# A change to a kernel

A Trainium2 kernel in raw Bass. Each change is traced through the code before it is run; then its result is given, and at the end why.

## The inputs

From the reference program:

~~~python
D_MODEL = 1024
BATCH = 1
SEQ = 512
DEPTH = 2
N_MIXERS = 2
N_META = 16
N_HEADS = 8
HEAD_DIM = D_MODEL // (2 * N_HEADS)
V_DIM = 2 * HEAD_DIM
CONV_WIDTH = 3
CONV_GROUPS = 8
D_FF = 4 * D_MODEL
Q_BLOCK = 128
RMS_EPS = 1e-6
N_ATTN_LAYERS = (DEPTH + 1) // 2
N_CONV_LAYERS = DEPTH // 2
DEPTH_2 = 1
CHUNK = 64
D_MIX = D_MODEL
D_POOL = D_MIX // 2
POOL_WINDOWS = (2, 4, 8, 16)
N_POOL_GROUPS = len(POOL_WINDOWS)
POOL_GROUP = D_POOL // N_POOL_GROUPS
D_RWKV = D_MIX - D_POOL
RWKV_HEAD = 64
N_RWKV_HEADS = D_RWKV // RWKV_HEAD
DECAY_LORA = 64
AAA_LORA = 64
D_SHIFT = 3 * D_RWKV + DECAY_LORA + AAA_LORA
D_IN = 2 * D_POOL + D_SHIFT + D_RWKV
NORM_EPS = 1e-6
GN_EPS = 64e-5
_drawn_inputs = setup_inputs
def setup_inputs(seed=0):
    out = dict(first_inputs(seed))
    for name, value in second_inputs(seed + 1).items():
        if name != "x":
            out[name + "_2"] = value
    return out
def setup_inputs(seed=0):
    import zlib
    import numpy as np
    out = dict(_drawn_inputs(seed))
    spreads = {}
    factors = {'pool_scale_2': 7.931,
     'a0_2': 6.386,
     'k_k_2': 21.71,
     'k_a_2': 3.415,
     'gn_gain_2': 6.109,
     'gn_bias_2': 28.195}
    for name, (base, spread) in spreads.items():
        noise = np.random.default_rng([zlib.crc32(name.encode()), seed]).standard_normal(out[name].shape)
        drawn = base * np.exp(spread * noise) if base else spread * noise
        out[name] = __import__('jax').numpy.asarray(drawn.astype(out[name].dtype))
    for name, factor in factors.items():
        out[name] = (out[name] * factor).astype(out[name].dtype)
    return out
~~~

## The kernel

This version passes the check below. Parts that the changes do not touch are left out, as marked.

~~~python
from contextlib import ExitStack
import math
import numpy as np
import concourse.bass as bass
from concourse import mybir
F32 = mybir.dt.float32
F32R = mybir.dt.float32r
ACT = mybir.ActivationFunctionType
ALU = mybir.AluOpType
P = 128
D = 1024
KT = D // P
META, SEQ = 16, 512
TOK = META + SEQ
# ... lines 15 to 23 left out
SPLIT = META + SEQ // 2
BANK = 512
# ... lines 26 to 29 left out
V_A0, V_KK, V_KA, V_RK, V_GG, V_GB, V_FG = (V_W0 + 4 * i for i in range(1, 8))
V_END = V_FG + 8
C_IDENT, C_ONES, C_DIST = 0, P, 2 * P
C_BLK = C_DIST + TOK
C_MDL, C_MR, C_ME, C_MD = C_BLK + P, C_BLK + 2 * P, C_BLK + 2 * P + 64, C_BLK + 3 * P
C_RESET = C_MD + 64
C_PFIX = C_RESET + SEQ
C_END = C_PFIX + 4 * 16
HD = 64
CH = 64
SUB = 16
NCH = SEQ // CH
PAIRS = 4
GN_EPS = 64e-5
DECAY = math.exp(-0.5)
POOL_W = (2, 4, 8, 16)
PAD = 16
OPEN = 6
LEAD = 4
O2_TILES = [(o, k) for o in range(LEAD) for k in range(KT - 2)] + [(o, KT - 2) for o in range(LEAD)]
O2_TILES += [(o, k) for o in range(LEAD, OPEN + 1) for k in range(KT - 1)] + [(o, KT - 1) for o in range(OPEN + 1)]
O2_TILES += [(KT - 1, k) for k in range(KT)]
O2_EARLY = OPEN * (KT - 1)
def where(cols):
    a, b = cols
    off = BANK - SPLIT
    return [(a, SPLIT, a + off, BANK), (SPLIT, b, BANK, b + off)], slice(a + off, b + off)
def part(cols, half=None):
    return where(cols)[0] if half is None else [where(cols)[0][half]]
# ... lines 59 to 64 left out
def block_slice(cols):
    p = block_part(cols)
    return slice(p[0][2], p[-1][3])
def tokens(cols, half=None, off=0):
    p = part(cols, half)
    return slice(p[0][0] - off, p[-1][1] - off)
# ... lines 71 to 92 left out
def program(nc, xT, vecs, consts, mats, weights, out):
    NBLK = weights.shape[0]
    with ExitStack() as whole:
# ... lines 96 to 101 left out
        con = sb("con", [P, C_END])
# ... lines 103 to 105 left out
        sq = sb("sq", [P, 2, TOK])
        acc = sb("acc", [P, TOK])
        rms = sb("rms", [P, TOK])
        rstd = sb("rstd", [P, 2, TOK])
        t1 = sb("t1", [P, 2, TOK])
        eps_t = sb("eps_t", [P, 2])
# ... lines 112 to 139 left out
        with ExitStack() as mlp:
            ah.append(sb("ah1", [P, KT, NW], F32R, mlp))
            al.append(sb("al1", [P, KT, NW], F32R, mlp))
# ... lines 143 to 146 left out
        with ExitStack() as tri:
            def mats_of(name, *shape):
                return sb(name, [P, *(shape or (NCH, CH))], F32, tri)
# ... lines 150 to 157 left out
        x2h = sb("x2h", [P, KT, SEQ], F32R, second)
        x2l = sb("x2l", [P, KT, SEQ], F32R, second)
        sg, av, cs, Gp, Gt, Gi, k2 = (sb(n, [P, SEQ], F32, second) for n in ("sg", "av", "cs", "Gp", "Gt", "Gi", "k2"))
        kn, tw = acc[:, 0:SEQ], con[0:HD, C_DIST:C_DIST + SEQ]
        z = sb("z", [P, 13, 1 + SEQ], F32, second)
        zu = sb("zu", [P, 4, PAD + SEQ], F32, second)
        gate = sb("gate", [P, 8, SEQ], F32, second)
        BK = sb("BK", [P, PAIRS, NCH, 2, CH], F32, second)
        bonus = sb("bonus", [P, PAIRS, SEQ], F32, second)
        g_end = sb("g_end", [P, PAIRS, NCH], F32, second)
        Sg = sb("Sg", [P, CH], F32, second)
        ET, B8 = (b.rearrange("p (c t) -> p c t", t=CH) for b in (k2[:], z[:, 0, 1:]))
        second.close()
        sgs, avs = (sg[:], sq[:, 1, 0:SEQ]), (av[:], sq[:, 0, 0:SEQ])
# ... lines 172 to 177 stand in the diff
        PV = whole.enter_context(nc.psum_tensor("PV", [P, BANK], F32))
        vec2_loaded = sem("vec2_loaded"); dist_loaded = sem("dist_loaded"); odd_ready = sem("odd_ready")
        vec_loaded = sem("vec_loaded"); con_loaded = sem("con_loaded")
        con2_loaded = sem("con2_loaded"); mat_loaded = sem("mat_loaded")
        h_loaded = [sem(f"h_loaded{k}") for k in range(KT)]
        w_loaded = [sem(f"w_loaded{i}") for i in range(2)]
# ... lines 184 to 207 left out
        def S(name):
            if name not in sems:
                sems[name] = sem(name)
            return sems[name]
        def bank(n):
            return (G[0][:, 0:BANK], G[0][:, BANK:], G[1][:, 0:BANK], G[1][:, BANK:], ST[:, 0:BANK], ST[:, BANK:],
                    PO[:], PV[:])[n]
# ... lines 215 to 218 left out
        def col(v, p):
            return vec[:, v + p:v + p + 1]
        HALF = [slice(0, 4), slice(4, 8)]
        ROW = [slice(0, HD), slice(HD, P)]
        B_IN2, B_O2 = 192, 217
        ident = con[:, C_IDENT:C_IDENT + P]
        ones = con[:, C_ONES:C_ONES + P]
        def gain(layer, n, k):
            if layer == 2:
                return col(V_N2, k)
# ... lines 229 to 246 left out
        def squared_tile(c, j, s4):
            return sq[:, s4 % 2] if c == 0 and j in (2, 3) else t1[:, s4 % 2]
# ... lines 249 to 271 left out
            h = HEADS - 1 if s == TURNS - 1 else (s - 7) // 3
            return h if (s % 3 == 1 and 0 <= h < HEADS - 1) or s == TURNS - 1 else None
        Z_SLOT = [0] + [i + p for p in range(PAIRS) for i in (1, 5, 9)]
        def feature_step(j):
            p, i = divmod(j - 2, 5)
# ... lines 277 to 289 stand in the diff
            steps = [(system_, 0, *t) for t in START]
            for p in range(PAIRS):
# ... lines 292 to 298 stand in the diff
                            steps.append((system_, p + 1, *starts[word]))
                    else:
# ... lines 301 to 316 stand in the diff
        system_, tail_, mix_, out_ = range(4)
        STEPS, ENDS = woven()
        def alpha(p, x, c):
            return z[ROW[x], 1 + p, 1 + CH * c:1 + CH * c + CH]
        def rcv(p, x, c):
            return z[ROW[x], 5 + p, 1 + CH * c:1 + CH * c + CH]
        def state(p, c):
            return z[:, 9 + p, 1 + CH * c:1 + CH * c + CH]
        block = whole.enter_context(nc.Block())
        @block.sync
        def _(sp):
            def load_rows(k):
                sp.dma_start(hres[:, k], xT[k * P:(k + 1) * P, :]).then_inc(h_loaded[k], 16)
            def load_first(b):
                sp.dma_start(raw[:, b], weights[b]).then_inc(w_loaded[b], 16)
            sp.dma_start(vec[:, 0:V_SUBLN], vecs[:, 0:V_SUBLN]).then_inc(vec_loaded, 16)
            load_rows(0)
            load_first(0)
            sp.dma_start(con[:, 0:C_DIST], consts[:, 0:C_DIST]).then_inc(con_loaded, 16)
# ... lines 336 to 338 left out
            sp.dma_start(vec[:, V_SUBLN:], vecs[:, V_SUBLN:]).then_inc(vec2_loaded, 16)
            sp.dma_start(con[:, C_DIST:C_BLK], consts[:, C_DIST:C_BLK]).then_inc(dist_loaded, 16)
            sp.dma_start(con[:, C_BLK:], consts[:, C_BLK:]).then_inc(con2_loaded, 16)
            sp.dma_start(mat[:], mats).then_inc(mat_loaded, 16)
            def load(b, j, s):
                if isinstance(b, int) and b < 2:
                    return
                sp.wait_ge(lo_ready, b - 1)
                src = weights[b] if isinstance(b, int) else weights[bass.ds(b, 1)].rearrange("b p n -> p (b n)")
                sp.dma_start(raw[:, s % 2], src).then_inc(w_loaded[s % 2], 16)
            blocks(sp, 0, NBLK, load)
            for k in LAST_ORDER:
                if k in BESIDE:
                    sp.wait_ge(S("beside_ready"), BESIDE.index(k) + 1)
                else:
                    sp.wait_ge(S("out_ready"), ALONE.index(k) + 1)
                sp.dma_start(out[k * P:(k + 1) * P, :], hres[:, k, META:]).then_inc(stored, 16)
            sp.wait_ge(stored, 16 * KT)
        @block.gpsimd
        def _(pool):
# ... lines 359 to 373 left out
            pool.wait_ge(S("BK_ready"), 4 * PAIRS)
# ... lines 375 to 404 left out
        def _(act):
            def split(b, s):
                if isinstance(b, int):
                    if b >= NBLK:
                        return
                    act.wait_ge(w_loaded[s % 2], 16 * (b // 2 + 1))
                    if b >= 4:
                        act.wait_ge(block_done, b - 3)
                nc.scalar.activation(whi[:, s], raw[:, s % 2], ACT.Copy).then_inc(hi_ready, 1)
            def step(b0, n, evac=None):
                def body(b, j, s):
                    if isinstance(b, int):
                        split(b + HELD, s)
                    else:
# ... lines 419 to 421 left out
                        nc.scalar.activation(whi[:, s], raw[:, s % 2], ACT.Copy).then_inc(hi_ready, 1)
# ... lines 423 to 425 left out
            def stat_root(s, cols, half=None):
# ... lines 427 to 433 left out
                nc.scalar.activation(rms[:, tokens(cols, half)], ST[:, pieces[0][2]:pieces[-1][3]], ACT.Sqrt,
                                     scale=1.0 / D if s % 2 else 1.0 / (32 * D), bias=eps_t[:, 0:1])\
                    .then_inc(rms_ready, 1)
            def sums_copied(s, cols, half):
                act.wait_ge(sq_used, sq_base(s) + KT * (half + 1))
                (_, _, p0, p1), = part(cols, half)
                nc.scalar.activation(t1[:, half, 0:p1 - p0], ST[:, p0:p1], ACT.Copy).then_inc(sums_out, 1)
            def post_squares(b0, i, cols, layer, n):
# ... lines 442 to 450 left out
                def half_square_of(j, half):
# ... lines 452 to 459 left out
                    nc.scalar.activation(sq[:, j % 2, c], m[:, j, c], ACT.Square).then_inc(psq_ready, 1)
                def input_row(k, half):
                    if k < KT:
# ... lines 463 to 465 left out
                        nc.scalar.activation(hi, hres[:, k, c], ACT.Copy, scale=gain(layer, n, k)).then_inc(x_hi, 1)
# ... lines 467 to 526 left out
            for k in range(KT):
                act.wait_ge(h_loaded[k], 16)
                nc.scalar.activation(xh[:, k], hres[:, k], ACT.Copy, scale=gain(0, 0, k)).then_inc(x_hi, 1)
# ... lines 530 to 535 left out
            nc.scalar.activation(t1[:, 0], ST[:, where(ALL)[1]], ACT.Copy).then_inc(sums_out, 1)
# ... lines 537 to 541 left out
            def turned_weights(t):
# ... lines 543 to 550 left out
                nc.scalar.activation(aT[0:META, t % 2, 0, 0:rows], mb[0:META, m0:m0 + rows], ACT.Copy).then_inc(at_copied, 1)
# ... lines 552 to 564 left out
            def exponentials(n):
                rows, w = queries(n % 5)[1], span(n % 5)
                for c in range(2):
# ... lines 568 to 570 left out
                    nc.scalar.activation(prob[0:rows, n % 2, c, 0:w], negs[0:rows, n % 2, c, 0:w], ACT.Exp, scale=-1.0,
                                         bias=nmax[0:rows, c, n:n + 1], accum_out=den[0:rows, c, n:n + 1])\
                        .then_inc(prob_ready, 1)
            def head_high(h):
                act.wait_ge(ot_ready, h + 1)
                nc.scalar.activation(ah[0][:, h, :], ST[:, where(NEED)[1]], ACT.Copy, scale=gsub[:, 0:1]).then_inc(a_hi, 1)
# ... lines 577 to 581 left out
            for s in range(TURNS):
                prev, cur = tiles(s - 1), tiles(s)
                if cur and s % 3 == 0:
# ... lines 585 to 590 left out
                    nc.scalar.activation(vtok[0:META, h % 2, 0, :], G[1][0:META, 0:P], ACT.Copy).then_inc(v_copied, 1)
# ... lines 592 to 628 left out
            for j in range(KT):
# ... lines 630 to 633 left out
                nc.scalar.activation(ah[1][:, j, 0:SEQ], m[:, j, 2:2 + SEQ], ACT.Copy).then_inc(a_hi, 1)
            post_squares(B_CO, 2, OUT, 1, 2)
            mlp(1, OUT, 3, (2, 0))
            for j in range(25):
                split(B_IN2 + j + HELD, (B_IN2 + j) % 4)
                p, i = feature_step(j)
                if j == 1:
                    act.wait_ge(S("shifted"), 1)
                    nc.scalar.activation(tw[:], z[0:HD, 0, 1:], ACT.Tanh).then_inc(S("tanh_ready"), 1)
                if i == 0:
# ... lines 644 to 646 left out
                    nc.scalar.activation(sgs[p % 2], bank(4), ACT.Sigmoid, bias=col(V_W0, p)).then_inc(S("sg_ready"), 1)
                    act.wait_ge(S("aa_ready"), p + 1)
                    nc.scalar.activation(avs[p % 2], bank(5), ACT.Sigmoid, bias=col(V_A0, p)).then_inc(S("av_ready"), 1)
# ... lines 650 to 652 left out
                    nc.scalar.activation(kn[:], z[:, 1 + p, 1:], ACT.Square, scale=col(V_KK, p)).then_inc(S("ksq_ready"), 1)
                if i == 1:
                    act.wait_ge(S("knorm_sum"), p + 1)
                    nc.scalar.activation(kn[:], bank(6), ACT.Sqrt).then_inc(S("kn_ready"), 1)
                    act.wait_ge(S("cp_ready"), p + 1)
                    nc.scalar.activation(Gt[:], cs[:], ACT.Exp, scale=-DECAY).then_inc(S("Gt_ready"), 1)
                    nc.scalar.activation(Gi[:], cs[:], ACT.Exp, scale=DECAY).then_inc(S("Gi_ready"), 1)
                    nc.scalar.activation(Gp[:], Gp[:], ACT.Exp, scale=-DECAY).then_inc(S("Gp_ready"), 1)
                for n in {20: range(4), 21: (4,), 22: (5,), 23: (6,), 24: (7,)}.get(j, ()):
                    act.wait_ge(tile_out, B_IN2 + 18 + n)
                    nc.scalar.activation(gate[:, n], gate[:, n], ACT.Silu).then_inc(S("gate_ready"), 1)
            def copy_out(need, n, done, dst, src):
                act.wait_ge(S(need), n)
                nc.scalar.activation(dst, src, ACT.Copy).then_inc(S(done), 1)
            def system(p, name, g):
                n2 = 2 * p + g + 1
                if name == "turn":
                    act.wait_ge(S("rv_turned"), p + 1)
                    for x in range(2):
                        nc.scalar.activation(UV[p % 2][x][ROW[1 - x]], chunks(bank(0))[ROW[1 - x]], ACT.Copy)\
# ... lines 673 to 690 left out
                    copy_out("q_ready", p + 1, "q_out", BK[:, p, :, 0, :], chunks(bank(4)))
                elif name == "pt":
                    copy_out("pt_ready", p + 1, "pt_out", BK[:, p, :, 1, :], chunks(bank(5)))
            def tail(p, name, c):
                if name == "y":
                    copy_out("y_ready", p + 1, "yt_out", gn_y, bank(7))
# ... lines 697 to 705 stand in the diff
                    act.wait_ge(S("ya_ready"), k + 1)
                else:
                    act.wait_ge(S("yb_ready"), k - 3)
                src = zu[:, k, PAD:] if k < 4 else z[:, 1 + k, 1:]
                nc.scalar.activation(x2h[:, k, :], src, ACT.Copy).then_inc(x_hi, 1)
            for steps in (STEPS, ENDS):
                for kind, n, name, g in steps:
                    if kind == system_:
                        system(n, name, g)
                        if n == PAIRS - 1 and name in ("z2", "q", "pt"):
                            last_high({"z2": g, "q": 2, "pt": 3}[name])
                    elif kind == tail_:
                        tail(n, name, g)
# ... lines 719 to 725 stand in the diff
                        split(b, b % 4)
            last_high(KT - 1)
            for j in range(KT):
                act.wait_ge(tile_out, B_O2 + j + 1)
                if j >= 2:
                    act.wait_ge(psq_added, POST_ADD * 4 + j - 1)
                nc.scalar.activation(sq[:, j % 2, 0:SEQ], hres[:, j, META:], ACT.Square).then_inc(psq_ready, 1)
                if j - 1 in BESIDE:
                    nc.scalar.activation(hres[:, j - 1, META:], hres[:, j - 1, META:], ACT.Copy, scale=col(V_FG, j - 1))\
                        .then_inc(S("rstd_copied"), 1)
            act.wait_ge(post_sum, 9)
            nc.scalar.activation(rms[:, 0:4], G[0][:, 0:4], ACT.Sqrt, scale=1.0 / D, bias=eps_t[:, 0:1]).then_inc(rms_ready, 1)
            act.wait_ge(S("rstd_spread"), 2)
            nc.scalar.activation(t1[:, 0, 0:SEQ], G[1][:, 0:BANK], ACT.Copy).then_inc(S("rstd_copied"), 1)
        @block.vector
        def _(dve):
            def stat_recip(s, cols, half=None):
                c = tokens(cols, half)
                dve.wait_ge(rms_ready, stat_count(s, half))
                nc.vector.reciprocal(rstd[:, s % 2, c], rms[:, c]).then_inc(rstd_ready, 1)
# ... lines 746 to 752 left out
            def add_square(i, j, cols, half=None):
                c = tokens(cols, half, cols[0])
                dve.wait_ge(psq_ready, POST_SQ * i + half_square(j, half))
                if j == 0:
                    nc.vector.tensor_copy(acc[:, c], sq[:, 0, c]).then_inc(psq_added, 1)
                else:
                    dve.wait_ge(psq_added, POST_ADD * i + half_added(j, half) - 1)
                    nc.vector.tensor_tensor(acc[:, c], acc[:, c], sq[:, j % 2, c], ALU.add).then_inc(psq_added, 1)
            def tile_to_m(j, acc_of, c, pos, before, count):
# ... lines 762 to 764 left out
                else:
                    dve.wait_ge(tile_out, j + (before + 1))
                    nc.vector.tensor_tensor(mt, acc_of[:, pos], mt, ALU.add).then_inc(count, 1)
            def out_tiles(b0, cols, before):
                def body(b, j, s):
                    dve.wait_ge(block_done, b + 1)
                    tile_to_m(j, G[s % 2], slice(0, cols[1] - cols[0]), block_slice(cols), before, tile_out)
# ... lines 772 to 776 left out
            def last_tiles(i, b0, cols, before, norm, pre):
# ... lines 778 to 884 left out
            nc.vector.memset(eps_t[:, 0:1], EPS).then_inc(oss_set, 1)
            nc.vector.memset(eps_t[:, 1:2], GN_EPS).then_inc(oss_set, 1)
# ... lines 887 to 901 left out
            for a in range(2):
                nc.vector.tensor_tensor_reduce(lamt[:, a, :], lam[:, a, 0, :], lam[:, a, 1, :], 1.0, 0.0, ALU.mult,
                                               ALU.add, lamd[:, a:a + 1]).then_inc(lam_prod, 1)
# ... lines 905 to 909 left out
            def scale_heads(h):
                hs = slice(5 * h, 5 * h + 5)
                dve.wait_ge(orms_ready, h + 1)
                nc.vector.reciprocal(orstd[:, hs], orms[:, hs]).then_inc(orstd_ready, 1)
# ... lines 914 to 921 left out
            def differences(t):
# ... lines 923 to 925 left out
                nc.vector.reciprocal(rden[0:rows, :, t:t + 1], den[0:rows, :, t:t + 1]).then_inc(coef_step, 1)
# ... lines 927 to 930 left out
                nc.vector.scalar_tensor_tensor(prob[0:rows, t % 2, 1, 0:w], prob[0:rows, t % 2, 1, 0:w],
                                               coef[0:rows, t:t + 1], prob[0:rows, t % 2, 0, 0:w],
                                               ALU.mult, ALU.add).then_inc(a_done, 1)
# ... lines 934 to 937 left out
            for s in range(TURNS):
# ... lines 939 to 946 left out
                for n in cur:
                    h, i = divmod(n, 5)
                    q0, rows = queries(i)
# ... lines 950 to 990 left out
            for j in range(KT):
# ... lines 992 to 999 left out
                nc.vector.tensor_scalar(y, gated[:, 0:SEQ], taps[0], None, ALU.mult).then_inc(conv_step, 1)
# ... lines 1001 to 1005 left out
                nc.vector.tensor_tensor(y, y, own[:, 2:2 + SEQ], ALU.mult).then_inc(conv_step, 1)
# ... lines 1007 to 1026 left out
            for j in range(25):
# ... lines 1028 to 1030 left out
                if 1 <= j <= 13:
# ... lines 1032 to 1039 left out
                    nc.vector.scalar_tensor_tensor(zi[:, 1:], t1[:, i % 2, PAD:], col(V_MU, Z_SLOT[i]), zi[:, 1:], ALU.mult,
                                                   ALU.add).then_inc(S("shifted"), 1)
                p, i = feature_step(j)
                if i == 2 and p or j == 4 + 5 * PAIRS:
                    q = (j - 4) // 5 - 1
                    dve.wait_ge(S("bonus_sum"), q + 1)
                    nc.vector.tensor_tensor(bonus[:, q], bank(7), z[:, 9 + q, 1:], ALU.mult).then_inc(S("bonus_ready"), 1)
# ... lines 1047 to 1049 left out
                if i == 1:
# ... lines 1051 to 1061 left out
                    nc.vector.scalar_tensor_tensor(k2[:], sgs[p % 2], 1.0, zk, ALU.add, ALU.mult).then_inc(S("k2_ready"), 1)
                elif i == 2:
# ... lines 1064 to 1066 left out
                    nc.vector.reciprocal(kn[:], kn[:]).then_inc(S("kr_ready"), 1)
# ... lines 1068 to 1080 left out
                elif i == 4:
                    nc.vector.tensor_copy(g_end[:, p], chunks(Gt[:])[:, :, CH - 1]).then_inc(S("end_ready"), 1)
# ... lines 1083 to 1091 left out
            def mask(c0):
                return con[:, c0:c0 + CH].unsqueeze(1).to_broadcast([P, 4, CH])
            def system(p, name, k):
                n2 = 2 * p + k + 1
                def add_out(need, dst, base, based, done):
                    dve.wait_ge(S(need), n2)
                    dve.wait_ge(S(based), n2)
                    nc.vector.tensor_tensor(dst, chunks(bank(4 + k)[:, 0:4 * CH]), base[:, HALF[k]], ALU.add)\
                        .then_inc(S(done), 1)
                if name == "gram":
                    dve.wait_ge(S("gram_ready"), n2)
                    for x in range(2):
                        r = ROW[x]
# ... lines 1105 to 1115 left out
                elif name == "turn":
                    dve.wait_ge(S("gram_out"), 12 * (p + 1))
                    for x in range(2):
                        r = ROW[x]
                        eye = con[r, C_IDENT + HD * x:C_IDENT + HD * x + HD].unsqueeze(1).to_broadcast([HD, NCH, CH])
                        nc.vector.tensor_tensor(Ya[r], DL[x][r], eye, ALU.add).then_inc(S("y1_out"), 1)
# ... lines 1122 to 1133 left out
                    add_out("z3_ready", Ya[:, HALF[k]], Yb, "y4_out", "z3_out")
            def tail(p, name, c):
                U = UV[p % 2]
                if name == "u":
                    if c == 0:
                        dve.wait_ge(S("q_out"), p + 1)
# ... lines 1140 to 1149 stand in the diff
                            .then_inc(S("u_out"), 1)
                elif name == "s":
                    end = g_end[:, p, c:c + 1]
                    dve.wait_ge(S("s_ready"), (NCH - 1) * p + c + 1)
                    if c == 0:
                        nc.vector.tensor_scalar(state(p, 1), bank(6)[:, CH:2 * CH], end, None, ALU.mult)\
                            .then_inc(S("s_out"), 1)
                    else:
                        dve.wait_ge(S("sg_out"), (NCH - 2) * p + c)
                        nc.vector.scalar_tensor_tensor(state(p, c + 1), bank(6)[:, CH:2 * CH], end, Sg[:], ALU.mult, ALU.add)\
# ... lines 1160 to 1186 stand in the diff
                nc.vector.tensor_tensor(x2l[:, k, :], src, x2h[:, k, :].bitcast(F32), ALU.subtract)\
                    .then_inc(x_ready, 1)
            for steps in (STEPS, ENDS):
                for kind, n, name, g in steps:
                    if kind == system_:
                        system(n, name, g)
                        if n == PAIRS - 1 and name == "q":
                            last_low(0)
                            last_low(1)
                        elif n == PAIRS - 1 and name == "pt":
                            last_low(3)
                    elif kind == tail_:
# ... lines 1199 to 1208 stand in the diff
                        dve.wait_ge(S("gate_ready"), n + 1)
                        nc.vector.scalar_tensor_tensor(zu[:, n, PAD:], bank(6 + n % 2), col(V_POOL, n), gate[:, n], ALU.mult,
                                                       ALU.mult).then_inc(S("ya_ready"), 1)
            last_low(KT - 1)
            for j in range(KT):
                if j < OPEN:
# ... lines 1215 to 1217 left out
                nc.vector.tensor_tensor(hres[:, j, META:], bank(j), hres[:, j, META:], ALU.add).then_inc(tile_out, 1)
# ... lines 1219 to 1221 left out
            nc.vector.reciprocal(rstd[:, 1, 0:4], rms[:, 0:4]).then_inc(rstd_ready, 1)
            dve.wait_ge(S("rstd_spread"), 1)
            for k in ALONE:
                nc.vector.scalar_tensor_tensor(hres[:, k, META:], hres[:, k, META:], col(V_FG, k), G[0][:, BANK:], ALU.mult,
                                               ALU.mult).then_inc(S("out_ready"), 1)
        @block.tensor
        def _(pe):
# ... lines 1229 to 1250 left out
            def post_stat(s, cols, half=None):
# ... lines 1252 to 1259 left out
                for t0, t1_, p0, p1 in part(cols, half):
                    last = nc.tensor.matmul(ST[:, p0:p1], ones, sq[:, 1, t0 - off:t1_ - off], start=False, stop=True,
# ... lines 1262 to 1394 left out
            def scores(n):
                h, i = divmod(n, 5)
                q0, rows = queries(i)
# ... lines 1398 to 1407 left out
                split = BANK - score_start(i)
# ... lines 1409 to 1442 left out
            def turn_values(h):
# ... lines 1444 to 1448 left out
                nc.tensor.transpose(G[1][0:META, 0:P], vT[:, h % 2, 0:META], ident).then_inc(v_turned, 1)
            def turn_head(h, s):
                pe.wait_ge(osc_ready, 5 * (h + 1))
                pe.wait_ge(negs_ready, 10 * HEADS if s == TURNS - 1 else 2 * tiles(s)[0])
                for i in range(5):
                    q0, rows = queries(i)
# ... lines 1455 to 1461 left out
            def quarter(s, i):
                ks = range(2 * i, 2 * i + 2)
# ... lines 1464 to 1476 left out
            def heads_out(j, ks):
                pe.wait_ge(a_ready, ks[-1] + 1)
# ... lines 1479 to 1580 left out
            blk = con[:, C_BLK:C_BLK + P]
            pe.wait_ge(con2_loaded, 16)
            pe.wait_ge(mat_loaded, 16)
            def mm(out_, lhsT, rhs, start=True, stop=True):
                return nc.tensor.matmul(out_, lhsT, rhs, start=start, stop=stop)
            for j in range(25):
# ... lines 1587 to 1597 left out
                if i == 0:
# ... lines 1599 to 1604 left out
                    mm(bank(4), mat[0:HD, ps], tw[:]).then_inc(S("ww_ready"), 1)
                    mm(bank(5), mat[HD:P, ps], z[HD:P, 0, 1:]).then_inc(S("aa_ready"), 1)
                elif i == 1:
# ... lines 1608 to 1610 left out
                    mm(bank(6), blk, kn[:]).then_inc(S("knorm_sum"), 1)
                if i == 1 and p or j == 3 + 5 * PAIRS:
# ... lines 1613 to 1616 left out
                    mm(bank(7), blk, sgs[q % 2]).then_inc(S("bonus_sum"), 1)
# ... lines 1618 to 1632 left out
            def system(p, name, g):
# ... lines 1634 to 1638 left out
                if name == "gram":
                    if p == 0 and g == 0:
                        pe.wait_ge(S("BK_ready"), 4 * PAIRS)
# ... lines 1642 to 1650 left out
                elif name == "lm":
                    if p:
                        pe.wait_ge(S(("q_out", "pt_out")[g]), p)
                    both(at4(4), al, lambda x, c: BK[ROW[x], p, c, x, :], g).then_inc(S("lm_ready"), 1)
                elif name == "turn":
                    pe.wait_ge(S("gram_out"), 12 * p + 12)
                    pe.wait_ge(S("bonus_ready"), PAIRS)
# ... lines 1658 to 1664 left out
                elif name == "D2":
                    if p == 0 and g == 0:
                        pe.wait_ge(S("bonus_ready"), PAIRS)
# ... lines 1668 to 1700 left out
                elif name == "td":
                    pe.wait_ge(S("bk_out"), 2 * p + 1)
                    pe.wait_ge(S("y4_out"), n2)
                    for c in range(4 * g, 4 * g + 4):
                        for x in range(2):
                            t = mm(at4(4)(x, c), of(Yb)(x, c), eye(x, c))
                        for x in range(2):
                            w = mm(at8(0)(x, c), LakT(x, c), UV[p % 2][x][ROW[1 - x], c, :])
# ... lines 1709 to 1729 left out
            def from_state(p, c):
                for x in range(2):
                    mm(at8(7)(x, c), state(p, c)[ROW[x]], rcv(p, x, c), stop=False)
            def from_chunk(p, c):
                for x in range(2):
                    last = mm(at8(7)(x, c), UV[p % 2][x][:, c, :], MR[p % 2][x][:, c, :], start=c == 0)
                return last
            def tail(p, name, c):
                U = UV[p % 2]
                if name == "u" and c:
                    if c == 1:
                        pe.wait_ge(S("pt_out"), p + 1)
                    pe.wait_ge(S("s_out"), (NCH - 1) * p + c)
                    for x in range(2):
                        last = mm(bank(6)[ROW[x], 0:CH], BK[ROW[x], p, c, 1, :], state(p, c)[ROW[x]])
                    last.then_inc(S("u_ready"), 1)
                    from_state(p, c)
                elif name == "s":
                    if p == 0 and c == 0:
                        pe.wait_ge(S("ya_ready"), 3)
                    pe.wait_ge(S("u_out"), 2 * (NCH * p + c + 1))
                    for x in range(2):
                        last = mm(bank(6)[ROW[x], CH:2 * CH], BKt[p % 2][x][:, c, :], U[x][:, c, :])
                    last.then_inc(S("s_ready"), 1)
                    if c == 0:
# ... lines 1755 to 1771 stand in the diff
                    pe.wait_ge(lo_ready, B_O2 + i // KT + 1)
                if o == 0:
                    pe.wait_ge(x_ready, x_base(5) + k + 1)
                if (o, k) == (0, 0):
                    pe.wait_ge(S("q_out"), PAIRS)
# ... lines 1777 to 1782 stand in the diff
                if i % KT == KT - 1:
                    last.then_inc(block_done, 1)
                elif k == KT - 1:
                    last.then_inc(S("sum_ready"), 1)
            for steps in (STEPS, ENDS):
                for kind, n, name, g in steps:
                    if kind == system_:
                        system(n, name, g)
                    elif kind == tail_:
# ... lines 1792 to 1794 left out
                    else:
# ... lines 1796 to 1798 left out
                        mm(bank(6 + n % 2), mat[:, SEQ + P * n:SEQ + P * n + P], (Gt, Gi, cs, Gp)[n][:])\
                            .then_inc(S("mix_ready"), 1)
            for i in range(O2_EARLY, KT * KT):
                last_tile(i)
            pe.wait_ge(psq_added, POST_ADD * 4 + half_added(KT - 2, None))
            for t in range(4):
                mm(G[0][:, t:t + 1], acc[:, P * t:P * t + P], ones[:, 0:1], t == 0, False)
            pe.wait_ge(psq_ready, POST_SQ * 4 + half_square(KT - 1, None))
            for t in range(4):
                last = mm(G[0][:, t:t + 1], sq[:, 1, P * t:P * t + P], ones[:, 0:1], False, t == 3)
            last.then_inc(post_sum, 1)
            pe.wait_ge(rstd_ready, stat_count(9))
            for b in (1, 2):
                for t in range(4):
                    last = mm(bank(b)[:, P * t:P * t + P], rstd[:, 1, t:t + 1].to_broadcast([P, P]), ident)
# ... lines 1814 to 1819 left out
def kernel(**inputs):
# ... lines 1821 to 1826 left out
    mu = layout(a["shift_mu_2"])[:, [12, *range(4, 8), *range(0, 4), *range(8, 12)]]
    second = [layout(a[n]) for n in ("w0_2", "a0_2", "k_k_2", "k_a_2", "r_k_2", "gn_gain_2", "gn_bias_2", "final_gain_2")]
    vecs = np.ascontiguousarray(np.concatenate([layout(a["norm_g"]), layout(a["subln_g"]), conv, lam,
                                                layout(a["norm_gain_2"]), layout(a["pool_scale_2"]), mu, *second], axis=1))
    mats = np.concatenate([np.concatenate([a["w_up_2"][0], a["a_up_2"][0]], axis=0),
                           a["pool_w_2"][0].transpose(1, 0, 2).reshape(P, SEQ)], axis=1)
# ... lines 1833 to 1859 left out
    last = weight_blocks(a["w_out_2"][0])
    last = np.stack([last[o, :, k * P:k * P + P] for o, k in O2_TILES])
# ... lines 1862 to 1865 left out
    for name, v in (("xT", xT), ("vecs", vecs), ("consts", consts), ("mats", mats), ("weights", weights)):
        arrays[name + "_dram"] = v
        args.append(nc.dram_tensor(name + "_dram", v.shape, F32, kind="ExternalInput").ap())
    args.append(nc.dram_tensor("out_dram", (D, SEQ), F32, kind="ExternalOutput").ap())
# ... lines 1870 to 1872 left out
~~~

## The check

Each version is built for the chip and then run in the instruction-level simulator with its race detector on. The run must end, and the outputs must be finite and agree with the reference within bounds. A version can fail by a data race, a semaphore race, a deadlock, NaN or inf, wrong values, a read of memory that it has not written, or a refusal by the build. The simulator fills memory that was never written with NaN and refuses most reads of bytes that still belong to an earlier tile.

## Change 1, to the kernel above

~~~diff
--- before.py
+++ after.py
@@ -172,6 +172,7 @@
         at_ = sq[:, 0, 0:SEQ].rearrange("p (c t) -> p c t", t=CH)
         Wm = rstd[:, 1, 0:SEQ].rearrange("p (c t) -> p c t", t=CH)
         gn_y, gn_sd, gn_c = acc[:, 0:SEQ], rms[:, 0:SEQ], rstd[:, 0, 0:SEQ]
+        gn_root, gn_rstd = rms[:, SEQ:SEQ + 8], rms[:, SEQ + 8:SEQ + 16]
         G = [whole.enter_context(nc.psum_tensor(f"G{i}", [P, 2 * BANK], F32)) for i in range(2)]
         ST = whole.enter_context(nc.psum_tensor("ST", [P, 2 * BANK], F32))
         PO = whole.enter_context(nc.psum_tensor("PO", [P, BANK], F32))
@@ -277,13 +278,13 @@
             return (p, i) if j >= 2 and p < PAIRS else (None, None)
         START = [("gram", 0), ("gram", 1), ("lm", 0), ("lm", 1)]
         CHAIN = [("u", 0)] + [(n, c + d) for c in range(NCH - 1) for n, d in (("s", 0), ("u", 1))]
-        TAIL = CHAIN + [("y", 0), ("mu", 0), ("sq", 0), ("var", 0), ("sd", 0)] + [("norm", i) for i in range(7)]
+        NORM = ("y", "mu", "sq", "var", "sd", "rs", "sp", "gn", "bo", "ga")
+        TAIL = CHAIN + [(n, 0) for n in NORM]
         MIXES = {"ht1": 0, "z10": 1, "z11": 2, "z20": 3}
-        CLOSING = ("norm1", "norm2", "norm3")
-        LATE = ('norm4', 'norm5', 'norm6')
-        PERIOD = ("u0 D20 D21 D40 norm4 D41 s0 turn0 u1 norm5 D80 y20 D81 s1 norm6 y21 y30 u2 bk0 y31 s2 u3 "
-                  "y40 s3 u4 y41 td0 s4 td1 u5 ht0 s5 ht1 u6 z10 z11 s6 z20 z21 u7 z30 z31 y0 gram0 q0 mu0 "
-                  "sq0 gram1 lm0 pt0 var0 lm1 sd0 norm0 norm1 norm2 norm3").split()
+        LATE = ("gn0", "bo0", "ga0")
+        PERIOD = ("u0 gn0 D20 D21 s0 turn0 u1 bo0 D40 s1 y20 u2 D41 s2 y21 u3 D80 ga0 y30 D81 s3 y31 u4 bk0 s4 "
+                  "y40 u5 y41 td0 s5 td1 u6 ht0 s6 ht1 u7 z10 z11 y0 z20 z21 mu0 sq0 z30 z31 gram0 q0 var0 sd0 "
+                  "rs0 gram1 lm0 pt0 sp0 lm1").split()
         def woven():
             tails = {n + str(g): (n, g) for n, g in TAIL}
             starts = {n + str(g): (n, g) for n, g in START}
@@ -292,7 +293,7 @@
                 for word in PERIOD:
                     if word in tails:
                         q = p - 2 if word in LATE else p - 1
-                        if q >= 0 and not (p == PAIRS - 1 and word in CLOSING):
+                        if q >= 0:
                             steps.append((tail_, q, *tails[word]))
                     elif word in starts:
                         if p + 1 < PAIRS:
@@ -301,16 +302,16 @@
                         steps.append((system_, p, word[:-1], int(word[-1])))
                     if p == 0 and word in MIXES:
                         steps.append((mix_, MIXES[word], "mix", 0))
-            other = []
-            closing = {0: 1, 1: 2, 3: 3, 5: 4, 7: 5, 9: 6}
-            for i, t in enumerate(TAIL):
+            closing = {("u", 1): "bo", ("s", 1): "ga"}
+            other = [(tail_, PAIRS - 2, "gn", 0)]
+            for t in TAIL:
                 other.append((tail_, PAIRS - 1, *t))
-                if i in closing:
-                    other.append((tail_, PAIRS - 2, "norm", closing[i]))
+                if t in closing:
+                    other.append((tail_, PAIRS - 2, closing[t], 0))
             ends, n = [], 0
             for i, t in enumerate(other):
                 ends.append(t)
-                more = min(n + (4 if i == 0 else 1 if i < len(other) - 5 else 2), O2_EARLY)
+                more = min(n + (4 if i == 0 else 1 if i < len(other) - 11 else 2), O2_EARLY)
                 ends += [(out_, j, "out", 0) for j in range(n, more)]
                 n = more
             return steps, ends + [(out_, j, "out", 0) for j in range(n, O2_EARLY)]
@@ -697,9 +698,12 @@
                 elif name == "sq":
                     act.wait_ge(S("yc_ready"), p + 1)
                     nc.scalar.activation(gn_sd, gn_c, ACT.Square).then_inc(S("ysq_ready"), 1)
+                elif name == "u" and 0 < c < NCH - 1:
+                    act.wait_ge(S("s_out"), (NCH - 1) * p + c)
+                    nc.scalar.activation(Sg[:], state(p, c), ACT.Copy, scale=g_end[:, p, c:c + 1]).then_inc(S("sg_out"), 1)
                 elif name == "sd":
-                    act.wait_ge(S("var_ready"), p + 1)
-                    nc.scalar.activation(gn_sd, bank(7), ACT.Sqrt, scale=1.0 / HD, bias=eps_t[:, 1:2])\
+                    act.wait_ge(S("gn_sum"), 2 * p + 2)
+                    nc.scalar.activation(gn_root, bank(7)[:, 0:8], ACT.Sqrt, scale=1.0 / HD, bias=eps_t[:, 1:2])\
                         .then_inc(S("sd_ready"), 1)
             def last_high(k):
                 if k < 4:
@@ -719,7 +723,7 @@
                         if n == PAIRS - 2 and name == "sd":
                             last_high(4)
                             last_high(5)
-                        elif n == PAIRS - 2 and (name, g) == ("norm", 6):
+                        elif n == PAIRS - 2 and name == "ga":
                             last_high(6)
                     elif kind == out_ and n % KT == KT - 1:
                         b = B_O2 + n // KT + 4
@@ -1140,10 +1144,6 @@
                         for x in range(2):
                             nc.vector.tensor_copy(U[x][ROW[x], 0, :], BK[ROW[x], p, 0, 0, :]).then_inc(S("u_out"), 1)
                         return
-                    if c < NCH - 1:
-                        dve.wait_ge(S("s_out"), (NCH - 1) * p + c)
-                        nc.vector.tensor_scalar(Sg[:], state(p, c), g_end[:, p, c:c + 1], None, ALU.mult)\
-                            .then_inc(S("sg_out"), 1)
                     dve.wait_ge(S("u_ready"), (NCH - 1) * p + c)
                     for x in range(2):
                         nc.vector.tensor_tensor(U[x][ROW[x], c, :], bank(6)[ROW[x], 0:CH], BK[ROW[x], p, c, 0, :], ALU.add)\
@@ -1160,27 +1160,24 @@
                             .then_inc(S("s_out"), 1)
                 elif name == "mu":
                     dve.wait_ge(S("yt_out"), p + 1)
-                    dve.wait_ge(S("mu_ready"), p + 1)
+                    dve.wait_ge(S("gn_sum"), 2 * p + 1)
                     nc.vector.scalar_tensor_tensor(gn_c, bank(7), -1.0 / HD, gn_y, ALU.mult, ALU.add)\
                         .then_inc(S("yc_ready"), 1)
-                elif name == "norm":
-                    if c < 4:
-                        if c == 0:
-                            dve.wait_ge(S("sd_ready"), p + 1)
-                        q = slice(P * c, P * c + P)
-                        nc.vector.reciprocal(gn_y[:, q], gn_sd[:, q]).then_inc(S("rs_ready"), 1)
-                    elif c == 4:
-                        dve.wait_ge(S("rs_ready"), 4 * (p + 1))
-                        nc.vector.scalar_tensor_tensor(gn_c, gn_c, col(V_GG, p), gn_y, ALU.mult, ALU.mult)\
-                            .then_inc(S("yn_ready"), 1)
-                    elif c == 5:
-                        dve.wait_ge(S("yn_ready"), p + 1)
-                        nc.vector.scalar_tensor_tensor(gn_c, gn_c, col(V_GB, p), bonus[:, p], ALU.add, ALU.add)\
-                            .then_inc(S("yw_ready"), 1)
-                    else:
-                        dve.wait_ge(S("yw_ready"), p + 1)
-                        dve.wait_ge(S("gate_ready"), 5 + p)
-                        nc.vector.tensor_tensor(z[:, 5 + p, 1:], gn_c, gate[:, 4 + p], ALU.mult).then_inc(S("yb_ready"), 1)
+                elif name == "rs":
+                    dve.wait_ge(S("sd_ready"), p + 1)
+                    nc.vector.reciprocal(gn_rstd, gn_root).then_inc(S("rs_ready"), 1)
+                elif name == "gn":
+                    dve.wait_ge(S("gn_spread"), p + 1)
+                    nc.vector.scalar_tensor_tensor(gn_c, gn_c, col(V_GG, p), bank(7), ALU.mult, ALU.mult)\
+                        .then_inc(S("yn_ready"), 1)
+                elif name == "bo":
+                    dve.wait_ge(S("yn_ready"), p + 1)
+                    nc.vector.scalar_tensor_tensor(gn_c, gn_c, col(V_GB, p), bonus[:, p], ALU.add, ALU.add)\
+                        .then_inc(S("yw_ready"), 1)
+                elif name == "ga":
+                    dve.wait_ge(S("yw_ready"), p + 1)
+                    dve.wait_ge(S("gate_ready"), 5 + p)
+                    nc.vector.tensor_tensor(z[:, 5 + p, 1:], gn_c, gate[:, 4 + p], ALU.mult).then_inc(S("yb_ready"), 1)
             def last_low(k):
                 src = zu[:, k, PAD:] if k < 4 else z[:, 1 + k, 1:]
                 dve.wait_ge(x_hi, x_base(5) + k + 1)
@@ -1199,10 +1196,10 @@
                         tail(n, name, g)
                         if n == PAIRS - 2 and name == "mu":
                             last_low(2)
-                        elif n == PAIRS - 2 and (name, g) == ("norm", 0):
+                        elif n == PAIRS - 2 and name == "rs":
                             last_low(4)
                             last_low(5)
-                        elif n == PAIRS - 1 and (name, g) == ("u", 5):
+                        elif n == PAIRS - 1 and (name, g) == ("u", 2):
                             last_low(6)
                     elif kind == mix_:
                         dve.wait_ge(S("mix_ready"), n + 1)
@@ -1755,17 +1752,25 @@
                         if p == 0:
                             pe.wait_ge(S("ya_ready"), 4)
                         else:
-                            pe.wait_ge(S("sd_ready"), p)
+                            pe.wait_ge(S("yn_ready"), p)
                     from_chunk(p, c)
                 elif name == "y":
                     pe.wait_ge(S("u_out"), 2 * NCH * (p + 1))
                     from_chunk(p, NCH - 1).then_inc(S("y_ready"), 1)
                 elif name == "mu":
                     pe.wait_ge(S("yt_out"), p + 1)
-                    mm(bank(7), blk, gn_y).then_inc(S("mu_ready"), 1)
+                    mm(bank(7), blk, gn_y).then_inc(S("gn_sum"), 1)
                 elif name == "var":
                     pe.wait_ge(S("ysq_ready"), p + 1)
-                    mm(bank(7), blk, gn_sd).then_inc(S("var_ready"), 1)
+                    for t in range(4):
+                        last = mm(bank(7)[:, 2 * t:2 * t + 2], gn_sd[:, P * t:P * t + P], con[:, C_BLK:C_BLK + P:HD])
+                    last.then_inc(S("gn_sum"), 1)
+                elif name == "sp":
+                    pe.wait_ge(S("rs_ready"), p + 1)
+                    for t in range(4):
+                        rs = gn_rstd[:, 2 * t:2 * t + 2].unsqueeze(2).to_broadcast([P, 2, HD])
+                        last = mm(bank(7)[:, P * t:P * t + P], rs, ident)
+                    last.then_inc(S("gn_spread"), 1)
             def last_tile(i):
                 o, k = O2_TILES[i]
                 if i % KT == 0:
@@ -1777,6 +1782,8 @@
                     pe.wait_ge(S("pt_out"), PAIRS)
                 if (o, k) == (OPEN, 0):
                     pe.wait_ge(S("sd_ready"), PAIRS)
+                if (o, k) == (KT - 1, 0):
+                    pe.wait_ge(S("yn_ready"), PAIRS)
                 w, ws = (B_O2 + i // KT) % 4, slice(P * (i % KT), P * (i % KT) + P)
                 for q, (wt, xt) in enumerate(((whi, x2h), (whi, x2l), (wlo, x2h))):
                     last = mm(bank(o), wt[:, w, ws], xt[:, k, :], k == 0 and q == 0, k == KT - 1 and q == 2)
~~~

### Trace

1. The diff, hunk by hunk:
   - `gn_root`, `gn_rstd`: new names in `rms` columns 512:520 and 520:528.
   - `TAIL`, `LATE`, `PERIOD`: the seven `norm` steps become rs, sp, gn, bo, ga. The period is reordered.
   - `woven`: the `CLOSING` test goes; `closing` now hangs bo and ga on u1 and s1; the threshold becomes 11.
   - ACT tail: "u" now writes `Sg` (`sg_out`); "sd" reads bank 7 columns 0:8.
   - ACT loop: `last_high(6)` moves to "ga".
   - DVE "u": the `Sg` product is removed with its `s_out` wait. "mu" waits on `gn_sum`. rs, gn, bo and ga are new.
   - DVE loop: `last_low(4)` and `(5)` move to "rs", `last_low(6)` to u2. `last_low(2)` stays at "mu".
   - PE: "s" with c=0 waits `yn_ready`; mu and var increment `gn_sum`; var is four two-column matmuls; sp is new.
   - `last_tile`: a `yn_ready` wait for o = 7.

2. New slices. `rms` is [P, TOK] with TOK = 528, so 512:528 is inside it. `gn_sd` covers 0:512, so there is no overlap.

3. Arithmetic of var. lhsT is `gn_sd` (128 channels by 128 tokens), and rhs is `con[:, C_BLK:C_BLK + P:HD]`, block columns 0 and 64. The output is 128 tokens by 2 heads at columns 2t:2t+2, so t = 0..3 fills 0:8. Each matmul has start true. That clears only bits in the bank, and no later matmul adds onto the earlier columns, so the data stays.

4. Arithmetic of sp. lhsT is the [P, 2, HD] broadcast of the reciprocal and rhs is `ident`, so out[channel, token] is the root's reciprocal for that channel's head. Four outputs of 128 columns fill bank 7, 512 fp32. Whether the builder takes a three-dimensional lhsT is not shown; the Trainium skill describes operands as several step and count pairs, which leaves room for it.

5. Are accesses to bank 7 ordered? ACT copies y (`yt_out`), and PE mu waits for that. DVE mu waits `gn_sum` 2p+1 and raises `yc_ready`; ACT squares, `ysq_ready`; PE var writes. ACT sd waits 2p+2; DVE rs waits `sd_ready`; PE sp waits `rs_ready`; DVE gn waits `gn_spread`; and the next `from_chunk(p, 0)` waits `yn_ready` ≥ p. Every handover has a wait.

6. Can `gn_sum` be met by the wrong increment? Both increments come from PE, where matmuls complete in program order. For p = 0 they give 1 and 2, for p = 3 they give 7 and 8. Var(p) cannot start before DVE mu(p) has passed its wait, by `yc_ready` and `ysq_ready`. The counts are unambiguous.

7. `Sg` on ACT. At p = 0, c = 1, ACT waits `s_out` ≥ 1, raised when `state(p, 1)` is written. DVE s1 waits `sg_out` ≥ 1. At c = 6 it waits 6, and the last s step needs `sg_out` 6p+6; six u steps per pair (c = 1..6) supply that. Overwriting `Sg` for c+1 waits for `s_out` from s(c), the reader of the old value. The scale is a [P, 1] column as in `gain(...)`. Both directions are covered.

8. Reuse of the small buffers. `gn_root` at pair p is written after `gn_sum` 2p+2, which depends on DVE mu(p), later than rs(p-1). `gn_rstd` is rewritten after var(p), later on PE than sp(p-1). `gn_y` is rewritten by ACT after it has itself waited for `yc_ready` and `gn_sum` of pair p-1. These hold.

9. The reordering against the `last_high` and `last_low` hooks. Take period p = 3, where tail words outside `LATE` have q = 2 = PAIRS - 2. The old order was "… z20 z21 u7 z30 z31 y0 gram0 q0 mu0 sq0". The new order is "… z20 z21 mu0 sq0 z30 z31 gram0 q0 var0 sd0". So mu0 has moved in front of z30, z31 and q0.

10. ACT's hooks in that period: `last_high({"z2": g, "q": 2, "pt": 3}[name])`. z20 gives `last_high(0)`, z21 gives `last_high(1)`, and q0 gives `last_high(2)`. The third `x_hi` increment therefore comes only after ACT has passed system "q" for n = 3.

11. DVE's hook: `if n == PAIRS - 2 and name == "mu": last_low(2)`, unchanged. `last_low(2)` starts with `dve.wait_ge(x_hi, x_base(5) + k + 1)`, i.e. base + 3. When DVE stands there, ACT has supplied base + 2. Can ACT supply the third? ACT passes sq0, since `yc_ready` was raised before the hook, and then meets `copy_out("q_ready", p + 1, "q_out", BK[:, p, :, 0, :], chunks(bank(4)))`, needing PE's q for pair 3.

12. Can PE run q for pair 3 while DVE has not done z30 and z31? The PE lines for q are left out. The printed DVE line for z3 is `add_out("z3_ready", Ya[:, HALF[k]], Yb, "y4_out", "z3_out")`, and `add_out` reads `chunks(bank(4 + k)...)`. At k = 0 that is bank 4, the bank in which q's result lands. PE must hold q until DVE has emptied bank 4 of the z3 product; q, being next after the solve's last z step, also plausibly reads what z3 writes to `Ya`. In the passing version such a wait for `z3_out` is needed, and its DVE increment preceded the hook there.

13. The cycle: DVE at `last_low(2)` waits for `x_hi` base + 3; ACT waits for `q_ready` = 4; PE waits for the z3 output of pair 3; DVE would produce that at z30 and z31, which its queue holds behind `last_low(2)`. The Trainium skill gives the VectorE queue as strict FIFO, so nothing overtakes. In the old order z30, z31 and q0 all came before mu0, which kept the hook harmless.

14. Does a similar swap hurt sd0 and pt0? sd0 now precedes pt0, so ACT does `last_high` in order 2, 4, 5, 3. `last_low(4)` needs five increments, met when 5 is done. `last_low(5)` needs the sixth, from pt0; that asks for the PE's pt, whose DVE inputs precede rs0 as far as printed. `x_ready` would then count rows out of order as well (2 before 0 and 1), but that lies beyond the stop.

15. Weighing. The new norm chain, the `Sg` move and the small matmuls hold up. The stop at `last_low(2)` in the fourth period does not depend on timing, since it follows from fixed queue orders. If PE lacked the wait inferred in step 12, the outcome would instead be a race on bank 4, less likely because the base version passes. The forecast is a deadlock.

Verdict before the run: it deadlocks (chance of passing: 5 in 100).

### Result

The version was refused by the build.

~~~text
AssertionError: matmul: the stationary operand (lhsT) lowers to [[528, 128], [1, 2], [0, 64]], which must be a [K, M] pattern with exactly one free dimension (got 3 dims including the partition dim); slice or rearrange lhsT so its free dims merge (the compiler back end: "RHS AP can only have one free dimension")
  line 1224, in program: @block.tensor
  line 1799, in _: tail(n, name, g)
  line 1772, in tail: last = mm(bank(7)[:, P * t:P * t + P], rs, ident)
  line 1582, in mm: return nc.tensor.matmul(out_, lhsT, rhs, start=start, stop=stop)
~~~

## Trying a fix

The message says that lhsT lowers to [[528, 128], [1, 2], [0, 64]]: a row of 528, two heads at step 1, each repeated 64 times. Steps 1 and 0 cannot merge, and here the stationary operand takes one free dimension. The change's `rs = ...to_broadcast([P, 2, HD])` in "sp" sets it off. A repair can spread each head alone: one column repeated HD times, into partitions `ROW[x]`, covers the same 128 channels.

The refusal hides the stop of steps 11 to 13, and the swapped hooks also let `x_ready` count rows 4 and 5 before 3, while `last_tile` reads row 3 after four increments. Hooks bound to q and pt of the last pair restore row order on both engines and leave `PERIOD` as the change set it.

~~~diff
--- before.py
+++ after.py
@@ -719,10 +719,10 @@
                         if n == PAIRS - 1 and name in ("z2", "q", "pt"):
                             last_high({"z2": g, "q": 2, "pt": 3}[name])
+                            if name == "pt":
+                                last_high(4)
+                                last_high(5)
                     elif kind == tail_:
                         tail(n, name, g)
-                        if n == PAIRS - 2 and name == "sd":
-                            last_high(4)
-                            last_high(5)
-                        elif n == PAIRS - 2 and name == "ga":
+                        if n == PAIRS - 2 and name == "ga":
                             last_high(6)
                     elif kind == out_ and n % KT == KT - 1:
@@ -1191,14 +1191,12 @@
                             last_low(0)
                             last_low(1)
+                            last_low(2)
                         elif n == PAIRS - 1 and name == "pt":
                             last_low(3)
+                            last_low(4)
+                            last_low(5)
                     elif kind == tail_:
                         tail(n, name, g)
-                        if n == PAIRS - 2 and name == "mu":
-                            last_low(2)
-                        elif n == PAIRS - 2 and name == "rs":
-                            last_low(4)
-                            last_low(5)
-                        elif n == PAIRS - 1 and (name, g) == ("u", 2):
+                        if n == PAIRS - 1 and (name, g) == ("u", 2):
                             last_low(6)
                     elif kind == mix_:
@@ -1769,6 +1767,7 @@
                     pe.wait_ge(S("rs_ready"), p + 1)
                     for t in range(4):
-                        rs = gn_rstd[:, 2 * t:2 * t + 2].unsqueeze(2).to_broadcast([P, 2, HD])
-                        last = mm(bank(7)[:, P * t:P * t + P], rs, ident)
+                        for x in range(2):
+                            rs = gn_rstd[:, 2 * t + x:2 * t + x + 1].to_broadcast([P, HD])
+                            last = mm(bank(7)[ROW[x], P * t:P * t + P], rs, ident)
                     last.then_inc(S("gn_spread"), 1)
             def last_tile(i):
~~~

Each sp operand now has one free dimension, the form of the kernel's final spread, and the two heads write disjoint quadrants of bank 7. Rows reach `x_hi` and `x_ready` in the order 0 to 5. ACT's increments at q and pt need only PE results whose VectorE inputs come earlier, so the waits should end. The risk left is in unprinted waits of the reordered solve, above all `turn0` now before `D40`. A pass is likelier than not. Chance of passing: 77 in 100.

The patched version passed the check.

The pass confirms that one head per matmul satisfies the builder and gives right values; the patched version was not run on a chip. The hook hunks were never tested alone, and the stop they address rests on left-out PE lines. "need only PE results" is false: `last_high` also waits for `ya_ready` or `yb_ready`. The patch cures the refusal; it gives up converting rows 4 and 5 at sd and rs, before pt.

## Why change 1 failed

Outside `perf_mode=DoubleRow`, the builder's rule, stated in its message, is that a stationary operand is a [K, M] pattern with exactly one free dimension; two free dims pass only if they merge. Before the change the norm chain used `blk` as the stationary operand of its sums and spread nothing, so no repeated pair of columns reached a matmul.

On a chip. The build refuses this version, so no program exists and nothing reaches a chip.

The trace in hindsight. Step 4 went wrong. It said the legality of the three-dimensional lhsT "is not shown" and let several step and count pairs leave "room for it". That general layout does not settle what a matmul's lhsT may be, and the strides were never written out. The printed closing code has a broadcast stationary operand, `rstd[:, 1, t:t + 1].to_broadcast([P, P])`, with one free dimension; that contrast marked the new shape as the doubtful one.

Steps 9 to 13 followed a real order change: `last_low(2)` stayed at "mu" while mu0 moved before z30, z31 and q0. The suspected deadlock is likely, but its PE link was inferred from left-out lines, and it was never run because the build stopped first. The patched version moves that hook to q, so its pass does not settle the point.

Step 14 gave ACT's order as 2, 4, 5, 3, but for `x_ready` it named only row 2. It did not say that rows 4 and 5 are counted there before row 3, which `last_tile` takes as ready after four increments. Step 15 was wrong to say that "the small matmuls hold up": the sp matmul is the one refused. It also ranked the inferred stop without counting a build refusal, which comes before any simulated run.

To carry over. When a change gives a matmul a new stationary operand, broadcast or not, write out its step and count pairs and, outside `perf_mode=DoubleRow`, check that the free ones merge into a single dimension. A pair of columns each repeated with step 0 does not.
